# A change to a kernel

A Trainium2 kernel in raw Bass. Each change is traced through the code before it is run; then its result is given, and at the end why.

## The inputs

From the reference program:

~~~python
D_MODEL = 1024
BATCH = 1
SEQ = 512
DEPTH = 2
MIX_WIDTH = D_MODEL
MLA_WIDTH = D_MODEL // 2
SGU_WIDTH = D_MODEL // 4
POOL_WIDTH = D_MODEL // 4
MLA_HEADS = 4
V_HEAD = MLA_WIDTH // MLA_HEADS
QK_NOPE = 64
QK_ROPE = 32
QK_HEAD = QK_NOPE + QK_ROPE
Q_LORA = D_MODEL // 4
KV_LORA = D_MODEL // 8
ROPE_THETA = 10000.0
Q_BLOCK = 128
SGU_HEADS = 4
SGU_HEAD_DIM = SGU_WIDTH // SGU_HEADS
CHUNK = 128
POOL_WINDOWS = (2, 4, 8, 16)
POOL_GROUPS = len(POOL_WINDOWS)
POOL_GROUP_DIM = POOL_WIDTH // POOL_GROUPS
IN_WIDTH = Q_LORA + KV_LORA + QK_ROPE + 2 * SGU_WIDTH + POOL_WIDTH
FFN_HIDDEN = -(-8 * D_MODEL // (3 * 256)) * 256
EPS = 1e-6
HG_HEADS = 4
HG_HEAD_DIM = 128
HG_DIM = HG_HEADS * HG_HEAD_DIM
GLA_HEADS = 4
GLA_DK = 64
GLA_DV = 128
GLA_KDIM = GLA_HEADS * GLA_DK
GLA_VDIM = GLA_HEADS * GLA_DV
GLA_RANK = 16
GLA_TAU = 16.0
LA_CHUNK = 64
NSA_HEADS = 8
NSA_KV_GROUPS = 2
NSA_REP = NSA_HEADS // NSA_KV_GROUPS
NSA_DH = 64
NSA_DIM = NSA_HEADS * NSA_DH
SLC_BLK = 64
def setup_inputs(seed=0):
    out = dict(first_inputs(seed))
    for name, value in second_inputs(seed + 1).items():
        if name != "x":
            out[name + "_2"] = value
    return out
def setup_inputs(seed=0):
    import zlib
    import numpy as np
    out = dict(_drawn_inputs(seed))
    spreads = {}
    factors = {'g_mix_norm': 3.57,
     'g_q_lat': 8.0,
     'g_kv_lat': 4.229,
     'g_q_head': 7.56,
     'g_k_head': 8.0,
     'g_sgu_v': 26.944,
     'b_spatial': 8.0,
     'g_out_mla': 6.026,
     'g_out_sgu': 8.0,
     'g_out_pool': 8.0,
     'g_ffn_norm': 6.457,
     'norm1_g_2': 4.216,
     'hg_lb_2': 8.0,
     'hg_norm_g_2': 44.994,
     'gla_b_2': 4.319,
     'gla_norm_g_2': 43.733,
     'cmp_pos_k_2': 157.688,
     'cmp_pos_v_2': 123.098,
     'cmp_w1_k_2': 10.016,
     'cmp_w2_k_2': 9.751,
     'norm2_g_2': 19.251,
     'final_norm_g_2': 25.788,
     'cmp_w1_v_2': 2.724}
    for name, (base, spread) in spreads.items():
        noise = np.random.default_rng([zlib.crc32(name.encode()), seed]).standard_normal(out[name].shape)
        drawn = base * np.exp(spread * noise) if base else spread * noise
        out[name] = __import__('jax').numpy.asarray(drawn.astype(out[name].dtype))
    for name, factor in factors.items():
        out[name] = (out[name] * factor).astype(out[name].dtype)
    return out
~~~

## The kernel

This version passes the check below. Parts that the changes do not touch are left out, as marked.

~~~python
import math
from contextlib import ExitStack
import numpy as np
import concourse.bass as bass
from concourse import mybir
F32 = mybir.dt.float32
F32R = mybir.dt.float32r
I32 = mybir.dt.int32
U32 = mybir.dt.uint32
ACT = mybir.ActivationFunctionType
ALU = mybir.AluOpType
AX_X = mybir.AxisListType.X
P = 128
T = 512
# ... lines 15 to 33 left out
def columns(spec):
    out, at = {}, 0
    for name, n in spec:
        out[name] = slice(at, at + n)
        at += n
    return out, at
CONST, NCONST = columns([
# ... lines 41 to 53 left out
    def __init__(self, sem, per, start=0):
        self.sem, self.per, self.start = sem, per, start
    def __call__(self, n, k):
        return self.sem, n * self.per + (self.start + k)
def build(nc, xT, pos, wstream, params, const, outT):
    ctx = ExitStack()
    with ctx:
# ... lines 61 to 90 left out
        bank = [ctx.enter_context(nc.psum_tensor(f"bank{i}", [P, T], F32)) for i in range(8)]
# ... lines 92 to 117 left out
        TURN0 = [(PT0[g[0]], sum(NT - st for st in g) * P) for g in TURNS]
        sq = view(W0 + 5120, 2, T)
        m1 = {name: view(at, *dims) for name, at, dims in [
# ... lines 121 to 129 left out
        m2 = {}
        at = 0
        for name, dims in [("hq", (4, T)), ("hk", (4, T)), ("hlf", (4, T)), ("hv", (NT, T)), ("hy", (4, T)),
                           ("gq", (2, T)), ("gk", (2, T)), ("glf", (2, T)), ("gv", (NT, T)), ("gy", (4, T)),
                           ("nv", (NT, 256)), ("gate", (NT, 24)), ("hid", (126,)), ("kc", (62,)), ("vc", (128,)),
                           ]:
            m2[name] = view(at, *dims)
            at += int(np.prod(dims))
        assert at <= W0, at
        m2["nq"] = view(0, 4, T)
# ... lines 140 to 145 left out
        nprobT = [view(W0 + 5120, 1280), view(6144, 1280)]
# ... lines 147 to 166 left out
        branch_raw = [m2[name][:, c, :] for name in ("hy", "gy", "nq") for c in range(4)]
# ... lines 168 to 189 left out
        EARLY = 6
        OWN = ZS + EARLY - BY_SCALAR
        MERGE = [("gate", n) for n in range(EARLY, 12)] + [("branch", n) for n in range(6)] + \
# ... lines 193 to 305 left out
        ns_t = later(at_t, 48)
        ns_o = later(at_o, 32)
        ns_od = later(lat_n, 16)
# ... lines 309 to 351 left out
        mg_c = later(mx_sd, EARLY + 1)
# ... lines 353 to 362 left out
        no_y = signal("nsa_out_copied", 4)
# ... lines 364 to 379 left out
        def raw_block(i):
            return m2["nq"][:, i - 1, :] if 1 <= i < 5 else {0: m2["ck"][:, 0, :], 5: m2["ks"][:, 0, :], 6: raw_kw}[i]
        def lin_value(head, s):
            v = m2["hv"] if head < 4 else m2["gv"]
            return v[:, s, (head % 4) * P:(head % 4 + 1) * P]
        def lin_gate(head):
            return (m2["hy"] if head < 4 else m2["gy"])[:, head % 4, :]
        def pair(w):
            return w // 2, w % 2
        def steps_of(w):
            return [step for step in range(NT * w + 2 if w else 0, NT * w + 6) if step < 8 * NT]
        def pair_bank(step, e):
            return bank[2 + 2 * (step % 2) + e]
        def halves(a, m, which):
            return a.rearrange("p (g two m) -> p g two m", two=2, m=m)[:, :, which, :]
        def ends(a, m, which):
            v = a.rearrange("p (g two m) -> p g two m", two=2, m=m)[:, :, which, m - 1:m]
            return v.broadcast_to([P, T // (2 * m), m])
        def compact(a, m):
            return a.rearrange("p (g m) -> p g m", m=m)
        def diagonal(s):
            flat = ST[s].rearrange("p a b -> p (a b)")
            return [flat[:, 640 * i:640 * i + P] for i in range(NT)]
        def diag4(s):
            off = W0 + 2048 * s
            return arena[:, off:off + 2560].rearrange("p (a b) -> p a b", b=640)[:, :, 0:P]
        Y = {}
        order = [("hi", 4, 0), ("gv", 4, 4), ("nv", 2, 8), ("low", 1, 10), ("hf", 4, 11),
                 ("gdec", 2, None), ("hq", 4, 15), ("hog", 4, 19), ("gog", 4, 23), ("gk", 2, 27), ("gq", 2, 29),
                 ("nq", 4, 31), ("nkc", 1, 35), ("nks", 1, 36), ("nkw", 1, 37), ("nvc", 1, 38)]
        for name, n, tile in order:
            for i in range(n):
                Y[name, i] = (len(Y), tile)
        YKEYS = list(Y)
        YN = 41
        FILLERS = YKEYS[BEFORE:]
        FILL = {}
        for u in range(6):
            levels = (0, 1, 3, 4, 5, 6, 7, 8) if u < 4 else (1, 2, 3, 4, 5, 6, 7, 8)
            FILL |= {(u, v): (FILLERS[2 * u + n // 4], n % 4) for n, v in enumerate(levels)}
        def tile_of(key):
            return Y[key][1] + key[1]
        def split_done(l, s):
            if BY_SCALAR <= s < ZS + EARLY:
                return w2_l(l, 2 * (s - BY_SCALAR) + 2)
            return w2_split(l, s + 1 if s < ZS else s + 1 - OWN)
        def stream_tile(s):
            return s if s < ZS else GATE_TILE[s - ZS]
# ... lines 428 to 434 stand in the diff
            if i < 2:
                return mg_mm(l, EARLY - 1 + i)
            kind, n = MERGE[i - 2]
            return mg_mm(l, n + 1) if kind == "gate" else br_mm(l, 2 * n + 2)
        def cmp_bank(hd):
            return bank[(2, 0)[hd % 2]]
        def y_bank(g):
            return bank[(g + 1) % 3 if g < BEFORE else g % 2]
        def pv_bank(head):
            return bank[(7, 2)[head % 2]]
        def tile_in(l, base, per, t):
            return slot[t % RING], l * (16 * per // RING) + 16 * ((base + t) // RING + 1)
        FREE1 = [(w1_split, k + 1) for k in range(6)] + [(z_mm, 9), (z_mm, 16)] + \
                [(w1_split, 7 + k) for k in range(4 + ND)] + ["pad"]
        FREE2 = [(w2_split, k + 1) for k in range(BY_SCALAR)] + [(w2_l, 2 * k + 2) for k in range(ZS - BY_SCALAR)]
        for t in range(39, 49):
            FREE2.append((ch_mm, HIDDEN_TILE.index(t) + 1) if t in HIDDEN_TILE else
                         (w2_l, 2 * (ZS - BY_SCALAR + GATE_TILE.index(t)) + 2))
        FREE2 += [(w2_split, BY_SCALAR + i + 1) for i in range(NMERGE + ND)]
        assert len(FREE1) == MIX1_TILES and len(FREE2) == MIX2_TILES, (len(FREE1), len(FREE2))
        @block.sync
        def _(sp):
            def load(t, r):
                sp.dma_start(ring[:, r, :],
                             wstream[bass.ds(t, 1)].rearrange("a p n -> p (a n)")).then_inc(slot[r], 16)
            def params_in(n):
                sp.dma_start(par[:, :], params[bass.ds(n, 1)].rearrange("a p n -> p (a n)")).then_inc(s_par.sem, 16)
            def layer(l, nf, base, per, free):
                mix = len(free)
                def wait_product(t):
                    if t < 0:
                        sp.wait_ge(*w_split(nf, t + 1))
                    elif t < mix:
                        if free[t] == "pad":
                            sp.wait_ge(*tile_in(l, base, per, t))
                        else:
                            sem, k = free[t]
                            sp.wait_ge(*sem(l, k))
                    else:
                        sp.wait_ge(*w_split(nf, t - mix + 1))
                for t in range(RING, mix + 2 * RING):
                    wait_product(t - RING)
                    load(l * per + (base + t), t % RING)
                sp.wait_ge(*f_ready(nf, ND))
# ... lines 479 to 483 left out
            def next_layer(nf, at):
                for t in range(RING):
                    sp.wait_ge(*w_split(nf, t - RING + 1))
                    load(at + t, t)
# ... lines 488 to 512 left out
        def _(pe):
            def product(out, lhsT, rhs, start=True, stop=True):
                return pe.matmul(out, lhsT, rhs, start=start, stop=stop)
            ALL = slice(0, P)
            def token_sums(b, parts):
                for m in range(NT):
                    for i, (a, rows) in enumerate(parts):
                        last = product(b[:, m:m + 1], a[rows, m * P:m * P + P], C("ones", rows)[:, 0:1],
# ... lines 521 to 532 left out
            def spread_heads(b, r, first, n):
                rows = P // n
                for m in range(NT):
                    for e in range(n):
                        col = 4 * m + first + e
                        last = product(b[rows * e:rows * e + rows, m * P:m * P + P],
                                       r[:, col:col + 1].broadcast_to([P, rows]), C("ident"))
                return last
            def block_product(out, pair_, k, hi, lo, start, stop):
                ks = slice(k * P, k * P + P)
                product(out, pair_[0][:, ks], hi, start, False)
                product(out, pair_[0][:, ks], lo, False, False)
                return product(out, pair_[1][:, ks], hi, False, stop)
            def token_tile(pair_, blocks, cols, outs, coming=None):
                for n, k in enumerate(blocks):
# ... lines 548 to 551 left out
                    for m in range(NT):
                        ts = slice(m * P, m * P + P)
                        product(outs[m], u_hi[k][:, ts], pair_[0][:, ws], k == 0 and m % per_bank == 0, False)
                        product(outs[m], u_hi[k][:, ts], pair_[1][:, ws], False, False)
                        last = product(outs[m], u_lo[k][:, ts], pair_[0][:, ws], False,
                                       k == ND - 1 and m % per_bank == per_bank - 1)
                return last
            def halves_product(out, w, k, hi, lo, start, stop):
                ks = slice(k * P, k * P + P)
                product(out, w_hi[:, w, ks], hi, start, False)
                product(out, w_hi[:, w, ks], lo, False, False)
                return product(out, w_lo[:, w, ks], hi, False, stop)
# ... lines 564 to 632 left out
            def mixer1(l):
# ... lines 634 to 636 left out
                def dense(g, s, blocks=range(ND)):
                    if 0 in blocks:
                        pe.wait_ge(*w1_split(l, s + 1 if g else 0))
                        z_wait(g)
                    for k in blocks:
# ... lines 642 to 646 left out
                    if ND - 1 in blocks:
# ... lines 648 to 654 left out
                def lat_sum(i):
                    blocks = ((0, 1), (2,))[i]
                    pe.wait_ge(*z_sq(l, blocks[-1] + 1))
                    token_sums(bank[3 + i], [(m1["sqlat"][:, c, :], ALL) for c in blocks]).then_inc(lat_ss.sem, 1)
# ... lines 659 to 661 left out
                def head_sum(i):
                    pe.wait_ge(*hd_sq(l, (3, 5)[i]))
                    parts = ((0, 0), (1, 1), (2, 2)) if i == 0 else ((3, 0), (4, 1))
                    for m in range(NT):
                        for n, (c, ind) in enumerate(parts):
                            last = product(bank[6][:, 4 * m:4 * m + 4], m1["hsq"][:, c, m * P:m * P + P],
                                           C("ind")[:, 4 * ind:4 * ind + 4], n == 0, n == len(parts) - 1)
                    last.then_inc(hd_ss.sem, 1)
                def rotate(i):
                    pe.wait_ge(*hd_n(l, 3 * i + 3))
                    product(bank[(5, 3)[i]][:, :], C("rot1"), (qx, kx)[i][:, 2, :]).then_inc(hd_rot.sem, 1)
# ... lines 673 to 689 left out
                for i in range(3):
                    z_wait(6 + i)
                    for c in range(2):
                        at = c * 384 + i * P
                        last = product(bank[(6 + i) % 3][:, :], ring[:, 6 % RING, at:at + P], m1["qlat"][:, c, :],
# ... lines 695 to 698 left out
                for i in range(2):
                    z_wait(9 + i)
                    product(bank[(9 + i) % 3][:, :], ring[:, 7 % RING, i * P:i * P + P], m1["kvlat"])\
                        .then_inc(z_mm.sem, 1)
                def value(m):
                    g = (11, 12, 14, 15)[m]
                    z_wait(g)
                    product(bank[g % 3][:, :], m1["kvlat"][:, m * P:m * P + P],
# ... lines 707 to 729 left out
                def score_pair(w):
                    for t in range(NT):
# ... lines 732 to 736 left out
                        for e in range(2):
                            rows = slice(64 * e, 64 * e + 64)
                            product(outs[e], qx[rows, w, t * P:t * P + P], kx[rows, w, 0:n], True, False)
                        for e in range(2):
                            rows = slice(32 * (2 * w + e), 32 * (2 * w + e) + 32)
                            last = product(outs[e], qx[rows, 2, t * P:t * P + P], kx[rows, 2, 0:n], False, True)
                        last.then_inc(at_s.sem, 1)
                def turn_pair(w, g):
                    if g == 0:
                        pe.wait_ge(*at_c(l, w + 1))
                    for e in range(2):
# ... lines 748 to 750 left out
                        for st in TURNS[g]:
                            at = PT0[st] - TURN0[g][0]
                            for t in range(st, NT):
                                off = PS0[t] + st * P
                                last = pe.transpose(bank[e][:, at + (t - st) * P:at + (t - st + 1) * P],
                                                    nprob[w][e][:, off:off + P], C("ident"))
                        last.then_inc(at_t.sem, 1)
                def pooled(b):
# ... lines 759 to 761 left out
                    product(pool_bank(b)[:, :], par[:, PAR1["w_pool"]][:, b * P:b * P + P],
                            m1["win_m"][:, b, :]).then_inc(pl_mm.sem, 1)
                def pv_pair(w):
# ... lines 765 to 767 left out
                    for st in (0, 1, 3, 2):
                        if w and st == 3:
                            pooled(1)
                        pe.wait_ge(*at_o(l, 6 * w + 2 * (0, 1, 2, 1)[st] + 2))
                        for e in range(2):
                            c = (2 * w + e) * P
                            last = product(bank[2 + e][:, st * P:T], m1["V"][:, st, c:c + P],
                                           aprobT[e][:, PT0[st]:PT0[st] + (NT - st) * P], st == 0, st == 2)
# ... lines 776 to 785 left out
                def gated(b):
                    for hh in range(2):
                        hd = 2 * b + hh
                        for m in range(NT):
                            last = product(bank[4 + b][64 * hh:64 * hh + 64, m * P:m * P + P],
# ... lines 791 to 820 left out
                def out_part(j, part, b):
                    blocks = ((4, 5, 6, 7), (0, 1, 2, 3))[part]
                    for k in blocks:
                        last = block_product(b[:, :], weights1(10 + j), k, mix_hi[k], mix_lo[k],
                                             k == blocks[0], k == blocks[-1])
# ... lines 826 to 847 left out
            def mixer2(l):
                def project(key, part=None):
# ... lines 850 to 854 left out
                    if name == "gdec":
                        pe.wait_ge(*y_out(l, Y["low", 0][0] + 1))
                        last = product(b[:, :], par[0:16, PAR2["w_gla"]][:, i * P:i * P + P], ropec[0:16, :])
                    elif name in ("hi", "gv"):
# ... lines 859 to 864 left out
                    elif name == "nv":
# ... lines 866 to 871 left out
                    else:
# ... lines 873 to 878 left out
                        for k in range(ND) if part is None else (2 * part, 2 * part + 1):
# ... lines 880 to 882 left out
                            product(out, hi_[:, ks], h_hi[:, k, :], k == 0, False)
                            product(out, hi_[:, ks], h_lo[:, k, :], False, False)
                            last = product(out, lo_[:, ks], h_hi[:, k, :], False, k == ND - 1)
                    if part in (None, 3):
                        last.then_inc(y_mm.sem, 1)
                for key in YKEYS[:BEFORE]:
# ... lines 889 to 891 left out
                    elif key == ("hi", 2):
                        norm_spread(2 * l + 4)
                    elif key == ("hf", 0):
                        pe.wait_ge(*y_out(l, Y["low", 0][0] + 1))
                        for m in range(NT):
                            last = product(bank[3][:, m * 24:(m + 1) * 24], ropes[32:56, m * P:m * P + P],
# ... lines 898 to 900 left out
                for u, q, k, lf, heads in LIN:
                    for v in range(10):
# ... lines 903 to 920 left out
                        elif v == 8:
# ... lines 922 to 926 left out
                        for n, (to, ks_, qs) in enumerate(parts):
                            for g, (head, lo, hi) in enumerate(heads):
                                i = product(bank[3 + (group + g) % 4][:, to], kv[lo:hi, ks_], qv[lo:hi, qs])
# ... lines 930 to 946 left out
                def rotation(i):
# ... lines 948 to 951 left out
                    product(rotation_bank(i)[:, :], C("rot2"), raw_block(i)).then_inc(rp_mm.sem, 1)
                def hidden(n):
# ... lines 954 to 956 left out
                    elif n == 2:
# ... lines 958 to 961 left out
                    for p in range(8 * (n % 2), 8 * (n % 2) + 8):
                        at = p % 8 * 2 * (T // 16) + p // 8
                        last = product(b[:, 0:3 * NCMP], ring[:, t % RING, (p % 8) * P:(p % 8) * P + P],
                                       data[:, :, at:at + NCMP], p == 0, p == 15)
                    last.then_inc(ch_mm.sem, 1)
                def early_gate(r, blocks=range(ND)):
                    if 0 in blocks:
                        pe.wait_ge(*split_done(l, ZS + r))
                        if r >= 2:
                            pe.wait_ge(*mg_c(l, r - 1))
                        elif r == 1:
                            pe.wait_ge(*lo_o(l, 7))
                    for k in blocks:
                        last = halves_product(bank[6 + r % 2][:, :], r % 2, k, h_hi[:, k, :], h_lo[:, k, :],
                                              k == 0, k == ND - 1)
                    if ND - 1 in blocks:
# ... lines 978 to 993 left out
                for i in range(4):
                    for g in range(2):
                        last = product(bank[5][32 * i:32 * i + 32, g * 64:g * 64 + 64], m2["hid"][:, 62 + g * 31:94 + g * 31],
# ... lines 997 to 1004 left out
                product(bank[4][:, 0:62], par[:, PAR2["w2_k"]], m2["hid"][:, 0:62]).then_inc(cc_mm.sem, 1)
                early_gate(2, range(4, ND))
                def cmp_scores(p):
                    if p:
                        pe.wait_ge(*cs_m(l, 2 * p))
                    for t in range(NT):
                        for e in range(2):
                            rows, g = slice(64 * e, 64 * e + 64), p // 2
                            last = product(cmp_bank(e)[:, t * NCMP:(t + 1) * NCMP],
                                           m2["nq"][rows, p, t * P:t * P + P],
                                           m2["kc"][rows, g * NCMP:(g + 1) * NCMP])
                            if t == NT - 1:
                                last.then_inc(cs_mm.sem, 1)
                def cmp_turn(p):
                    pe.wait_ge(*cs_p(l, p + 1))
                    for hd in (2 * p, 2 * p + 1):
                        if hd >= 2:
                            pe.wait_ge(*cs_o(l, hd - 1))
                        for t in range(NT):
                            last = pe.transpose(bank[4 + hd % 2][0:NCMP, t * P:t * P + P],
                                                cm[p % 2][:, hd % 2, t * NCMP:(t + 1) * NCMP], C("ident"))
                        last.then_inc(cs_t.sem, 1)
                pe.wait_ge(*cc_o(l, 2))
                pe.wait_ge(*rp_o(l, 8))
                cmp_scores(0)
                cmp_scores(1)
                early_gate(3)
                early_gate(4, range(4))
                cmp_turn(0)
                cmp_scores(2)
                cmp_turn(1)
                cmp_scores(3)
                early_gate(4, range(4, ND))
                early_gate(5)
                cmp_turn(2)
                cmp_turn(3)
                pe.wait_ge(*mg_c(l, EARLY))
                pe.wait_ge(*rp_o(l, 16))
                def pair_scores(steps):
                    for step in steps:
                        w, t = step // NT, step % NT
                        j, win = pair(w)
                        keys = (m2["ks"], m2["kw"])[win]
                        if step >= 2:
                            pe.wait_ge(*ns_m(l, step - 1))
                        for e in range(2):
                            rows = slice(64 * e, 64 * e + 64)
                            last = product(pair_bank(step, e)[:, 0:(t + 1) * P], m2["nq"][rows, j, t * P:t * P + P],
                                           keys[rows, j // 2, 0:(t + 1) * P])
                        last.then_inc(ns_s.sem, 1)
                def pair_turn(w, g):
                    if not 0 <= w < 8:
                        return
# ... lines 1058 to 1094 stand in the diff
                        last.then_inc(ns_v.sem, 1)
                def lin_spread(hd):
                    if hd >= 4:
                        pe.wait_ge(*lo_n(l, hd - 3))
                    spread(bank[2 + hd % 4], four(lo_rstd, hd)).then_inc(lo_rs.sem, 1)
                def merge_gate(i, n, blocks=range(ND)):
# ... lines 1101 to 1110 stand in the diff
                                              k == 0, k == ND - 1)
                    if ND - 1 in blocks:
                        last.then_inc(mg_mm.sem, 1)
                def merge_branches(i, n):
                    pe.wait_ge(*w2_split(l, BY_SCALAR + i + 1))
                    for r in (2 * n, 2 * n + 1):
                        if r < 3:
                            pe.wait_ge(*lo_n(l, 8))
                            pe.wait_ge(*yb_r(l, 4 * r + 4))
                        else:
                            pe.wait_ge(*br_m(l, r - 2))
                        for c in range(4):
                            y = 4 * (r % 3) + c
                            last = halves_product(branch_bank(r)[:, :], i % 2, 4 * (r % 2) + c, branch_hi[y],
                                                  branch_lo[y], c == 0, c == 3)
                        last.then_inc(br_mm.sem, 1)
                pe.wait_ge(*cs_o(l, 8))
                pair_scores(steps_of(0))
                merge_gate(0, EARLY, range(4))
                for w in range(1, 9):
                    steps = steps_of(w)
                    pair_scores(steps[0:2])
                    pair_turn(w - 2, 1)
                    pair_turn(w - 2, 2)
                    if w == 1:
                        merge_gate(0, EARLY, range(4, ND))
                    if w == 8:
                        pe.wait_ge(*ns_m(l, 32))
                        pe.wait_ge(*lo_rc(l, 1))
                        for hd in range(4):
                            lin_spread(hd)
                    pair_pv(w - 2, (0, 1, 3, 2))
                    pair_scores(steps[2:4])
                    pair_turn(w - 1, 0)
                for g, part in enumerate(((0, 1, 2), (3, 4, 5), (6, 7))):
                    if g > 0:
                        pair_turn(7, g)
                    merge_gate(1, EARLY + 1, part)
                pair_pv(7, (0, 1, 3, 2))
                for hd in range(4, 8):
                    lin_spread(hd)
                for i, (kind, n) in enumerate(MERGE):
                    if kind == "branch":
                        merge_branches(i, n)
                    elif i > 1:
# ... lines 1156 to 1158 left out
            def lin_pv(l, head):
# ... lines 1160 to 1166 left out
                for st in range(NT):
                    last = product(pv_bank(head)[:, st * P:T], lin_value(head, st), ST[head % 2][:, st, st * P:T],
                                   st == 0, st == NT - 1)
# ... lines 1170 to 1183 left out
        def _(po):
# ... lines 1185 to 1192 left out
            def mixer1(l):
                for s in range(10 + ND):
# ... lines 1195 to 1198 left out
                    elif 4 <= s < 8:
                        po.wait_ge(*z_mm(l, s - 1))
                    elif s in (8, 9):
# ... lines 1202 to 1204 left out
                    elif s in (10, 11):
# ... lines 1206 to 1208 left out
                    elif s >= 12:
# ... lines 1210 to 1219 left out
            def mixer2(l):
                def split(s, it=0, clear=None):
# ... lines 1222 to 1227 left out
                    elif 4 <= s < 17:
                        po.wait_ge(*y_mm(l, s - 1))
                    elif s >= 17:
                        po.wait_ge(y_mm.sem, l * y_mm.per + it * 6 + (y_mm.start + s + 1))
                    halves(ring[:, s % RING, :], weights2(s), w2_h, l * w2_h.per + it * 6 + (w2_h.start + s + 1), w2_split)
                def split_merge(i):
# ... lines 1234 to 1237 left out
                    elif i == 2:
# ... lines 1239 to 1253 left out
            def ffn(l, nf, base, mix, per):
                def split(s, it=0):
# ... lines 1256 to 1260 left out
                    elif s < 2 * FB + 2:
# ... lines 1262 to 1296 left out
        def _(sc):
# ... lines 1298 to 1302 left out
            def front(n, nf, first=False):
                if not first:
                    sc.wait_ge(*s_par(nf, 16))
                for j in range(ND):
# ... lines 1307 to 1309 left out
                    elif j % 2 == 0:
# ... lines 1311 to 1314 left out
                    sc.activation(bank[j][:, :], x[:, j, :], ACT.Copy, scale=g)
                    sc.activation(u_hi[j], x[:, j, :], ACT.Copy, scale=g).then_inc(u_h.sem, 1)
# ... lines 1317 to 1321 left out
            def ffn(n, nf, gains, nsq):
                for j in range(ND):
                    sc.wait_ge(*x_ready(n, j + 1))
                    sc.activation(h_hi[:, j, :], x[:, j, :], ACT.Copy, scale=gains[:, j:j + 1]).then_inc(h_h.sem, 1)
# ... lines 1326 to 1329 left out
                sc.activation(rstd[:, 0, :], bank[6][:, :], ACT.Copy).then_inc(n_rp.sem, 1)
# ... lines 1331 to 1337 left out
            def mixer1(l):
# ... lines 1339 to 1341 left out
                def copy_z(g, dst, square=None, rows=ALL, done=None):
# ... lines 1343 to 1345 left out
                    sc.activation(dst, z_bank(g)[:, :], ACT.Copy).then_inc(z_out.sem, 1)
# ... lines 1347 to 1354 left out
                for b in range(2):
# ... lines 1356 to 1358 left out
                    sc.activation(m1["v"][:, 2 * b:2 * b + 2, :].rearrange("p a b -> p (a b)"), bank[1 + b][:, :],
                                  ACT.Copy).then_inc(z_out.sem, 1)
# ... lines 1361 to 1378 left out
                for m in range(NT):
                    sc.activation(m1["v"][:, m, :], m1["v"][:, m, :], ACT.Copy, scale=sg_rstd[:, m:m + 1])\
# ... lines 1381 to 1390 left out
                def copy_pair(w, g):
                    at, n = TURN0[g]
                    if w and g == 0:
                        sc.wait_ge(*at_v(l, 1))
                    for e in range(2):
                        sc.wait_ge(*at_t(l, 6 * w + 2 * g + e + 1))
                        sc.activation(aprobT[e][:, at:at + n], bank[e][:, 0:n], ACT.Copy).then_inc(at_o.sem, 1)
# ... lines 1398 to 1400 left out
                def out_high(c):
                    sc.activation(mix_hi[c], bank[2 + c % 2][:, :], ACT.Copy, scale=par[:, PAR1["g_out"]][:, c:c + 1])\
# ... lines 1403 to 1418 left out
                for b in range(2):
# ... lines 1420 to 1422 left out
                    sc.activation(mix[:, 6 + b, :], pool_bank(b)[:, :], ACT.Copy, scale=col).then_inc(pl_o.sem, 1)
# ... lines 1424 to 1436 left out
                for c in range(4, ND):
                    sc.wait_ge(*mx_n(l, c - 3))
                    sc.activation(mix_hi[c], mix[:, c, :], ACT.Copy).then_inc(wo_h.sem, 1)
# ... lines 1440 to 1442 left out
                sc.activation(rstd[:, 1, :], bank[5][:, :], ACT.Copy).then_inc(mx_c.sem, 1)
            def mixer2(l):
                def copy_out(key):
# ... lines 1446 to 1448 left out
                    if name in ("hi", "gv"):
                        sc.wait_ge(*y_mm(l, 4 if name == "hi" else 8))
                        src = bank[i + (0 if name == "hi" else 4)]
                        sc.activation(m2["hv" if name == "hi" else "gv"][:, i, :], src[:, :], ACT.Copy,
                                      scale=rstd4[:, i:i + 1]).then_inc(y_out.sem, 1)
                        return
                    if name == "nv":
                        sc.wait_ge(*y_mm(l, 10))
                        for m in (2 * i, 2 * i + 1):
                            last = sc.activation(m2["nv"][:, m, :], bank[i][:, (m % 2) * 256:(m % 2) * 256 + 256],
                                                 ACT.Copy, scale=rstd4[:, m:m + 1])
# ... lines 1460 to 1465 left out
                    elif name == "low":
                        sc.activation(ropes[32:56, :], b[32:56, :], ACT.Sigmoid)
                        last = sc.activation(ropec[0:16, :], b[0:16, :], ACT.Copy)
                    elif name == "gdec":
# ... lines 1470 to 1472 left out
                    elif name in ("hq", "hog", "gog"):
                        last = sc.activation(m2[{"hq": "hq", "hog": "hy", "gog": "gy"}[name]][:, i, :], b[:, :], ACT.Silu)
                    elif name in ("gq", "nq"):
                        last = sc.activation(m2[name][:, i, :], b[:, :], ACT.Copy, scale=0.125)
                    else:
# ... lines 1478 to 1481 left out
                        if name == "nvc":
                            last = sc.activation(by_residue(dst), by_token(b[:, :]), ACT.Copy)
                        else:
                            last = sc.activation(dst, b[:, :], ACT.Copy)
                    last.then_inc(y_out.sem, 1)
                def high(n, half):
# ... lines 1488 to 1493 left out
                    sc.activation(weights2(s)[0][:, c], ring[:, t % RING, c], ACT.Copy).then_inc(w2_a.sem, 1)
                def gate_copy(r):
                    sc.wait_ge(*mg_mm(l, r + 1))
                    sc.activation(m2["sig0"][:, r, :], bank[6 + r % 2][:, :], ACT.Copy).then_inc(mg_c.sem, 1)
                norm_std(2 * l + 4)
                for j in range(ND):
                    sc.wait_ge(*hn(l, j + 1))
                    sc.activation(h_hi[:, j, :], low_part[:, j, :], ACT.Copy).then_inc(hh_t.sem, 1)
# ... lines 1502 to 1504 left out
                sc.activation(m2["gate"].rearrange("p m n -> p (m n)"), bank[3][:, 0:NT * 24], ACT.Copy)
# ... lines 1506 to 1535 left out
                def out_sum(hd):
                    sc.wait_ge(*lo_ss(l, hd + 1))
                    sc.activation(four(lo_var, hd), pv_bank(hd)[:, 0:NT], ACT.Copy).then_inc(lo_o.sem, 1)
# ... lines 1539 to 1573 left out
                sc.activation(lo_std, lo_var, ACT.Sqrt, bias=eps(ALL), scale=1 / P).then_inc(lo_sd.sem, 1)
                def cmp_hidden(kv):
                    b = bank[5 - kv]
                    sc.wait_ge(*ch_mm(l, 2 * kv + 2))
                    sc.activation(small[:, 40 + kv:41 + kv], b[:, 2 * NCMP:2 * NCMP + 1], ACT.Copy).then_inc(ch_b.sem, 1)
                    sc.wait_ge(*ch_b(l, kv + 1))
                    sc.activation(m2["hid"][:, 62 * (1 - kv):62 * (1 - kv) + 62], b[:, 0:62], ACT.Gelu_apprx_tanh,
                                  bias=small[:, 40 + kv:41 + kv]).then_inc(ch_g.sem, 1)
                def cmp_exp(p):
                    sc.wait_ge(*cs_d(l, p + 1))
                    sc.activation(cm[p % 2], cm[p % 2], ACT.Exp).then_inc(cs_e.sem, 1)
                def cmp_copy(hd):
                    sc.wait_ge(*cs_t(l, hd + 1))
                    rows = slice(32 * (hd % 4), 32 * (hd % 4) + NCMP)
                    sc.activation(m2["cmpT"][rows, hd // 4, :], bank[4 + hd % 2][0:NCMP, :], ACT.Copy).then_inc(cs_o.sem, 1)
                gate_copy(0)
                cmp_hidden(0)
                high(12, 0)
                high(12, 1)
                gate_copy(1)
                sc.wait_ge(*cc_mm(l, 1))
                sc.activation(m2["vc"], bank[5][:, 0:P], ACT.Copy).then_inc(cc_o.sem, 1)
                cmp_hidden(1)
                high(13, 0)
                high(13, 1)
                sc.wait_ge(*cc_mm(l, 2))
                sc.activation(m2["kc"], bank[4][:, 0:62], ACT.Copy).then_inc(cc_o.sem, 1)
                gate_copy(2)
                cmp_exp(0)
                cmp_exp(1)
                high(14, 0)
                high(14, 1)
                gate_copy(3)
                for hd in range(2):
                    cmp_copy(hd)
                high(15, 0)
                high(15, 1)
                for hd in range(2, 4):
                    cmp_copy(hd)
                cmp_exp(2)
                gate_copy(4)
                cmp_exp(3)
                gate_copy(5)
                for hd in range(4, 8):
# ... lines 1618 to 1624 stand in the diff
                            sc.wait_ge(*ns_m(l, NT * w + t + 1))
                            for e in range(2):
                                c = 8 * (w % 2) + 4 * e + t
                                p_ = nprob[w % 3][e][:, PS0[t]:PS0[t] + (t + 1) * P]
                                last = sc.activation(p_, p_, ACT.Exp, bias=small[:, c:c + 1], scale=-1.0,
                                                     accum_out=small[:, 16 + c:17 + c])
                            last.then_inc(ns_e.sem, 1)
                    if w == 1:
                        sc.wait_ge(*mg_mm(l, EARLY + 1))
                        sc.activation(gate_raw, gate_bank(EARLY)[:, :], ACT.Copy).then_inc(mg_c.sem, 1)
                    if 1 <= w < 9:
                        if w >= 2:
                            sc.wait_ge(*ns_v(l, w - 1))
                        if w >= 3 and w % 2 == 1:
                            pair_out((w - 3) // 2)
                        for g in range(2):
                            at, n = TURN0[g]
                            for e in range(2):
                                sc.wait_ge(*ns_t(l, 6 * (w - 1) + 2 * g + e + 1))
                                sc.activation(nprobT[e][:, at:at + n], bank[6 + e][:, 0:n], ACT.Copy)\
                                    .then_inc(ns_o.sem, 1)
                pair_out(3)
                for n in range(EARLY + 1):
                    sc.wait_ge(*mg_c(l, n + 1))
                    raw, out = (m2["sig0"][:, n, :],) * 2 if n < EARLY else (gate_raw, m2["sig"][:, 0, :])
                    sc.activation(out, raw, ACT.Sigmoid).then_inc(mg_s.sem, 1)
                sc.wait_ge(*mg_s(l, EARLY + 1))
                for c in range(12):
                    sc.wait_ge(*(lo_n(l, c + 1) if c < 8 else no_y(l, c - 7)))
                    sc.activation(branch_hi[c], branch_raw[c], ACT.Copy).then_inc(yb_h.sem, 1)
                def gate_out(n):
                    sc.wait_ge(*mg_mm(l, n + 1))
                    if n >= 2 * EARLY:
                        sc.wait_ge(*br_m(l, n - 5))
                    sc.activation(m2["sig"][:, n % 6, :], gate_bank(n)[:, :], ACT.Sigmoid).then_inc(mg_s.sem, 1)
                def merged_high(j):
                    sc.wait_ge(*br_a(l, 2 * j + 2))
                    sc.activation(m_hi[j], m2["m"][:, j, :], ACT.Copy).then_inc(wo_h.sem, 1)
                for n in range(EARLY + 1, 24):
                    gate_out(n)
                    if n == 17:
                        for j in range(4):
                            merged_high(j)
                    elif n == 20:
# ... lines 1669 to 1693 left out
        def _(ve):
# ... lines 1695 to 1726 left out
            def ffn(n, nf, last=False):
# ... lines 1728 to 1752 left out
                for j in range(ND):
# ... lines 1754 to 1757 left out
                    elif last and j > 1:
# ... lines 1759 to 1966 left out
            def mixer2(l):
# ... lines 1968 to 1999 left out
                def place(v, group0, heads):
                    for n, (hd, _, _) in enumerate(heads):
# ... lines 2002 to 2009 left out
                        at = CONST["ident"].start + v * P
                        if v == 0:
                            mask = cst[:, at:at + P].unsqueeze(1).broadcast_to([P, NT, P])
                            last = mul(diag4(hd % 2), b[:, :].rearrange("p (a b) -> p a b", a=NT), mask)
                        elif v < 8:
                            m = 1 << (v - 1)
                            n = P // (2 * m)
                            mask = cst[:, at:at + P].rearrange("p (g two m) -> p g two m", two=2, m=m)[:, :, 1, :]
# ... lines 2018 to 2022 left out
                        elif v == 8:
# ... lines 2024 to 2100 left out
                def rope(i):
# ... lines 2102 to 2111 left out
                    if 1 <= i < 5:
                        add(m2["nq"][:, i - 1, :], ropec, ropes).then_inc(rp_o.sem, 1)
# ... lines 2114 to 2141 left out
                    mul(cm_rec, cm_rec, C("validcmp").unsqueeze(1).broadcast_to([P, 2, NT])).then_inc(cs_n.sem, 1)
                    ve.wait_ge(*cs_n(l, 4 * p + 3))
                    mul(cm_rec, cm_rec, gates[:, 2 * p:2 * p + 2, :, 0]).then_inc(cs_n.sem, 1)
                    ve.wait_ge(*cs_n(l, 4 * p + 4))
                    mul(c, c, per_tile(cm_rec)).then_inc(cs_p.sem, 1)
                rope(0)
                lows(11)
                for i in range(1, 5):
                    rope(i)
                ve.wait_ge(*lo_sd(l, 1))
                ve.reciprocal(lo_rstd, lo_std).then_inc(lo_rc.sem, 1)
                ve.memset(mask[:, 0:3 * P], 0.0).then_inc(ns_z.sem, 1)
                ve.tensor_copy(mask[:, 3 * P:4 * P], C("negdiag")).then_inc(ns_z.sem, 1)
                lows(12)
                rope(5)
                lows(13)
                cmp_shift(0)
                cmp_shift(1)
                cmp_norm(0)
                lows(14)
                cmp_norm(1)
                rope(6)
                cmp_shift(2)
                lows(15)
                cmp_shift(3)
                cmp_norm(2)
                cmp_norm(3)
                def pair_scale(w):
                    j, win = pair(w)
                    ve.wait_ge(*ns_e(l, NT * (w + 1)))
                    c = 8 * (w % 2)
                    inv = small[:, 32 + c:40 + c]
                    ve.reciprocal(inv, small[:, 16 + c:24 + c]).then_inc(ns_w.sem, 1)
                    ve.wait_ge(*ns_w(l, 2 * w + 1))
                    inv2 = inv.rearrange("p (e m) -> p e m", e=2)
                    mul(inv2, inv2, gates[:, 2 * j:2 * j + 2, :, 1 + win]).then_inc(ns_w.sem, 1)
                    ve.wait_ge(*ns_w(l, 2 * w + 2))
                    for e in range(2):
                        for t in range(NT):
                            v = nprob[w % 3][e][:, PS0[t]:PS0[t] + (t + 1) * P]
                            last = ve.tensor_scalar(v, v, small[:, 32 + c + 4 * e + t:33 + c + 4 * e + t], None, ALU.mult)
                    last.then_inc(ns_c.sem, 1)
                def last_turned(w):
                    at, n = TURN0[2]
# ... lines 2186 to 2193 stand in the diff
                        pair_scale(w - 1)
                    for step in steps_of(w):
                        ws, t = step // NT, step % NT
                        ve.wait_ge(*ns_s(l, step + 1))
                        if ws >= 3 and t == 0:
                            ve.wait_ge(*ns_t(l, 6 * (ws - 2)))
                        ve.memset(small[:, 60 + t:61 + t], 0.0)
                        for e in range(2):
                            c = 8 * (ws % 2) + 4 * e + t
                            n = (t + 1) * P
                            last = ve.tensor_tensor_reduce(
                                nprob[ws % 3][e][:, PS0[t]:PS0[t] + n], pair_bank(step, e)[:, 0:n],
                                mask[:, 4 * P - n:4 * P], op0=ALU.add, op1=ALU.min, scale=-1.0, scalar=3e38,
                                accum_out=small[:, c:c + 1])
                        last.then_inc(ns_m.sem, 1)
                        if w >= 2 and step == NT * w + 3:
                            last_turned(w - 2)
                    if w == 8:
                        last_turned(6)
                last_turned(7)
                for hd in range(8):
                    ve.wait_ge(*lo_rs(l, hd + 1))
                    y = lin_gate(hd)
                    mul(y, y, bank[2 + hd % 4][:, :]).then_inc(lo_n.sem, 1)
                for c in range(12):
                    ve.wait_ge(*yb_h(l, c + 1))
                    ve.tensor_tensor(branch_lo[c], branch_raw[c], branch_hi[c].bitcast(F32), ALU.subtract)\
                        .then_inc(yb_r.sem, 1)
                def merged_low(j):
                    ve.wait_ge(*wo_h(l + LAYERS, j + 1))
                    ve.tensor_tensor(m_lo[j], m2["m"][:, j, :], m_hi[j].bitcast(F32), ALU.subtract)\
                        .then_inc(wo_r.sem, 1)
                for r in range(24):
                    j, b = r // 3, r % 3
                    sig = m2["sig0" if r < EARLY else "sig"][:, r % 6, :]
                    m = m2["m"][:, j, :]
                    out = (m, ropec, ropes)[b]
                    ve.wait_ge(*mg_s(l, r + 1))
                    ve.wait_ge(*br_mm(l, r + 1))
                    mul(out, sig, branch_bank(r)[:, :]).then_inc(br_m.sem, 1)
                    if b > 0:
                        ve.wait_ge(*br_m(l, r + 1))
                        if b == 2:
                            ve.wait_ge(*br_a(l, 2 * j + 1))
# ... lines 2238 to 2243 left out
                    elif r == 21:
# ... lines 2245 to 2317 left out
def constants(hg_lb):
# ... lines 2319 to 2325 left out
    for m in range(P):
        if m % 64 < 8:
            rot[m + 8, m] = -1
        elif m % 64 < 16:
# ... lines 2330 to 2332 left out
    for m in range(P):
        at = m % 32
        rot[m - at + (at + 16) % 32, m] = -1 if at < 16 else 1
# ... lines 2336 to 2396 left out
def stream2(w_in, w1_k, w1_v, branches, w_out, gate, up, down):
    sizes = dict(hq=512, hf=512, hi=512, hog=512, gq=256, gk=256, gv=512, glr=16, gog=512, nq=512, nkc=128,
                 nvc=128, nks=128, nvs=128, nkw=128, nvw=128, ngate=24, mgate=3072)
    s, at = {}, 0
    for name, n in sizes.items():
        s[name] = w_in[:, at:at + n]
        at += n
# ... lines 2404 to 2407 left out
    out += [column_tiles(s[n]) for n in ("hf", "hq", "hog", "gog", "gk", "gq", "nq", "nkc", "nks", "nkw", "nvc")]
# ... lines 2409 to 2475 left out
~~~

## The check

Each version is built for the chip and then run in the instruction-level simulator with its race detector on. The run must end, and the outputs must be finite and agree with the reference within bounds. A version can fail by a data race, a semaphore race, a deadlock, NaN or inf, wrong values, a read of memory that it has not written, or a refusal by the build. The simulator fills memory that was never written with NaN and refuses most reads of bytes that still belong to an earlier tile.

## Change 1, to the kernel above

~~~diff
--- before.py
+++ after.py
@@ -428,7 +428,11 @@
         def rotation_bank(i):
             return bank[(0, 1, 3, 2, 0, 1, 3)[i]]
         def gate_bank(n):
-            return bank[1] if n == EARLY else bank[(0, 6, 7)[(n - EARLY - 1) % 3]]
+            return bank[1] if n < EARLY + 2 else bank[(6, 7, 0)[(n - EARLY - 2) % 3]]
+        def turn_bank(w, g, e):
+            if g == 2 and w < 7:
+                return bank[1][:, e * 2 * P:(e + 1) * 2 * P]
+            return bank[6 + e]
         def branch_bank(r):
             return bank[3 + r % 3]
         def merge_freed(l, i):
@@ -1058,37 +1062,38 @@
                     if g == 0:
                         pe.wait_ge(*ns_c(l, w + 1))
                     for e in range(2):
-                        if g > 0:
+                        if g == 2 and w == 0:
+                            pe.wait_ge(*mg_c(l, EARLY + 1))
+                        elif g == 2 and w < 7:
+                            pe.wait_ge(*ns_od(l, 2 * w))
+                        elif g > 0:
                             pe.wait_ge(*ns_o(l, 4 * w + 2 * g + e - 1))
                         elif w > 0:
-                            pe.wait_ge(*ns_od(l, 2 * w - 1 + e))
+                            pe.wait_ge(*ns_o(l, 4 * w - 1 + e))
                         for st in TURNS[g]:
                             at = PT0[st] - TURN0[g][0]
                             for t in range(st, NT):
                                 off = PS0[t] + st * P
-                                last = pe.transpose(bank[6 + e][:, at + (t - st) * P:at + (t - st + 1) * P],
+                                last = pe.transpose(turn_bank(w, g, e)[:, at + (t - st) * P:at + (t - st + 1) * P],
                                                     nprob[w % 3][e][:, off:off + P], C("ident"))
                         last.then_inc(ns_t.sem, 1)
                 def pair_pv(w, blocks):
                     if not 0 <= w < 8:
                         return
                     j, win = pair(w)
-                    if win == 0 and 0 in blocks:
-                        if j == 1:
-                            pe.wait_ge(*mg_c(l, EARLY + 1))
-                        elif j >= 2:
-                            pe.wait_ge(*no_y(l, j - 1))
+                    if win == 0 and 0 in blocks and j > 0:
+                        pe.wait_ge(*no_y(l, j))
                     at = 128 * win + 64 * (j // 2)
                     for st in blocks:
                         pe.wait_ge(*(ns_od(l, 2 * w + 2) if st == 2 else ns_o(l, 4 * w + 2 * (st > 0) + 2)))
                         for e in range(2):
-                            last = product(bank[j % 2][64 * e:64 * e + 64, st * P:T], m2["nv"][:, st, at:at + 64],
+                            last = product(bank[0][64 * e:64 * e + 64, st * P:T], m2["nv"][:, st, at:at + 64],
                                            nprobT[e][:, PT0[st]:PT0[st] + (NT - st) * P], win == 0 and st == 0, False)
                     if win and 2 in blocks:
                         for e in range(2):
                             hd = 2 * j + e
                             rows = slice(32 * (hd % 4), 32 * (hd % 4) + NCMP)
-                            last = product(bank[j % 2][64 * e:64 * e + 64, :],
+                            last = product(bank[0][64 * e:64 * e + 64, :],
                                            m2["vc"][rows, (j // 2) * 64:(j // 2) * 64 + 64],
                                            m2["cmpT"][rows, hd // 4, :], False, True)
                     if 2 in blocks:
@@ -1101,10 +1106,12 @@
                     if 0 in blocks:
                         pe.wait_ge(*w2_split(l, BY_SCALAR + i + 1))
                         if n == EARLY + 1:
-                            pe.wait_ge(*no_y(l, 3))
+                            pe.wait_ge(*ns_od(l, 14))
                         elif EARLY + 1 < n < EARLY + 4:
                             pe.wait_ge(*ns_od(l, 16))
-                        elif n >= EARLY + 4:
+                        elif n == EARLY + 4:
+                            pe.wait_ge(*no_y(l, 4))
+                        elif n > EARLY + 4:
                             pe.wait_ge(*mg_s(l, n - 2))
                     for k in blocks:
                         last = halves_product(gate_bank(n)[:, :], i % 2, k, h_hi[:, k, :], h_lo[:, k, :],
@@ -1618,7 +1625,7 @@
                     cmp_copy(hd)
                 def pair_out(j):
                     sc.wait_ge(*ns_v(l, 2 * j + 2))
-                    sc.activation(m2["nq"][:, j, :], bank[j % 2][:, :], ACT.Copy).then_inc(no_y.sem, 1)
+                    sc.activation(m2["nq"][:, j, :], bank[0][:, :], ACT.Copy).then_inc(no_y.sem, 1)
                 for w in range(10):
                     if w < 8:
                         for t in range(NT):
@@ -2186,8 +2193,8 @@
                     if w:
                         ve.wait_ge(*ns_v(l, w))
                     for e in range(2):
-                        ve.wait_ge(*ns_t(l, 6 * w + 5 + e))
-                        ve.tensor_copy(nprobT[e][:, at:at + n], bank[6 + e][:, 0:n]).then_inc(ns_od.sem, 1)
+                        ve.wait_ge(*ns_t(l, 6 * w + (6 if w < 7 else 5 + e)))
+                        ve.tensor_copy(nprobT[e][:, at:at + n], turn_bank(w, 2, e)[:, 0:n]).then_inc(ns_od.sem, 1)
                 ve.wait_ge(*ns_z(l, 2))
                 for w in range(9):
                     if w >= 1:
~~~

### Trace

1. The diff, hunk by hunk.
- `gate_bank`: gates 6 and 7 use bank 1; gates 8, 9, 10, 11, … cycle through banks 6, 7, 0. New `turn_bank`: for g = 2, w < 7 it gives bank 1 columns 0:256 (e = 0) and 256:512 (e = 1), otherwise `bank[6 + e]`.
- `pair_turn`: new waits on `mg_c`, `ns_od`, `ns_o`; the transposes write `turn_bank`.
- `pair_pv`: every j accumulates in bank 0; the entry wait is `no_y(l, j)`.
- `merge_gate`: new waits for n = 7 (`ns_od` 14), n = 10 (`no_y` 4); n > 10 keeps its wait (`mg_s` n − 2).
- `pair_out`: ScalarE reads bank 0.
- `last_turned`: waits `ns_t` 6w + 6 for w < 7 and reads `turn_bank(w, 2, e)`.

2. Width of the half bank. `TURNS` is left out. From `6 * w + 2 * (0, 1, 2, 1)[st] + 2` in `pv_pair`, st = 0 is group 0, st = 1 and 3 are group 1, st = 2 is group 2. Widths are 4·128 = 512, (3 + 1)·128 = 512, 2·128 = 256. Group 2 writes columns 0:128 and 128:256 of a 256-column view, so both e fit in bank 1, and `[:, 0:n]` with n = 256 matches. The operands stay fp32 PSUM for TensorE and VectorE, and the VectorE copy has a single PSUM input.

3. Counter meaning. `ns_t` counts 6w + 2g + e + 1. `ns_o` counts 4w + 2g + e + 1 for g = 0, 1. `ns_od` counts 2w + e + 1. Each has one incrementing engine, so a value names one instruction. `ns_v` reaches w + 1 after `pair_pv(w)`, and `no_y` reaches j + 1 after `pair_out(j)`.

4. Bank 1 during the loop. Can TensorE write one half while VectorE reads the other? The Trainium skill's page "PSUM — Partial Sum Buffer" states that two engines in one bank and quadrant collide even at disjoint columns, so the whole bank needs ordering.
- w = 0: `pair_turn(0, 2)` waits `mg_c(l, EARLY + 1)` = 7, the ScalarE copy of gate 6 out of bank 1 (six `gate_copy` calls, then `gate_raw`). VectorE waits `ns_t` 6, after both halves.
- w = 3: TensorE waits `ns_od` 6, both copies of `last_turned(2)`; VectorE waits `ns_t` 24.
- w = 6: TensorE waits `ns_od` 12; VectorE waits `ns_t` 42.
Writes and reads of bank 1 alternate, each behind a completed increment. Transposes into one bank overwrite and accumulate nothing; gate 6 finished its group at loop trip 1.

5. Banks 6 and 7. Turn (w, 0, e) waits `ns_o` 4w − 1 + e = 4(w − 1) + 2 + e + 1, ScalarE's copy of (w − 1, g = 1, e) from `bank[6 + e]`. For w = 1 that is 3 and 4; for w = 7 it is 27 and 28. For w − 1 ≤ 6 no group 2 data lands in banks 6 and 7, so that copy is the last reader. Turn (w, 1, e) waits 4w + 1 + e, the g = 0 copy. Turn (7, 2, e) takes the `g > 0` branch: 31 + e, the (7, 1, e) copy. `last_turned(7)` waits 47 + e and reads only `bank[6 + e]`, a different bank from the one still being written.

6. `nprobT` reuse. VectorE's group 2 write still follows `ns_v(l, w)`, and ScalarE's writes for turn w follow `ns_v(l, w)` through `ns_v(l, w - 1)` at loop index w + 1. `pair_pv` still waits `ns_od` 2w + 2 and `ns_o`. Nothing here moved.

7. Bank 0 as the single accumulator. `pair_pv(2)` (j = 1) waits `no_y` 1, the copy `pair_out(0)`; `pair_pv(4)` waits 2; `pair_pv(6)` waits 3. `pair_out(j)` waits `ns_v` 2j + 2, the end of the win = 1 half. The start flag at win = 0, st = 0 writes all 512 columns on partitions 64e:64e + 64, two quadrants per e, so e = 1 leaves e = 0's bits alone. No other matmul enters bank 0 inside the loop. j = 0 used bank 0 already, after `cs_m` waits in `cmp_scores`; the last `cs_m` reader lines are left out and unchanged. The dropped `mg_c` wait guarded bank 1 and now sits in `pair_turn`.

8. Can the new waits form a cycle?
- `no_y` 1: TensorE asks at trip 4. ScalarE issues `pair_out(0)` at its w = 3, after exps needing `ns_m` 16 and `ns_v` 2. `ns_v` 2 comes at TensorE trip 3; steps 14, 15 are scored in trip 3 (`steps_of(3)` = 14…17). VectorE reaches step 15 after `last_turned(0)` and waits `ns_t` 6 at step 12, done in trip 2. All are earlier than trip 4.
- `no_y` 3 at trip 8: ScalarE w = 7 needs `ns_m` 32 and `ns_v` 6; steps 30, 31 and `pair_pv(5)` are in trip 7. VectorE needs `last_turned(4)`, turned in trip 6.
- `mg_c` 7 at trip 2: ScalarE w = 1 needs `ns_m` 8 and `mg_mm` 7, both fed by trip 1.
- `ns_o` 4w − 1 + e at the end of trip w + 1: `pair_pv(w − 1)` in the same trip already waited `ns_o` 4(w − 1) + 4 = 4w, so it is met.
- `ns_od` 2w: `pair_pv(w − 1)` of the previous trip waited that same value.
- `ns_t` 6w + 6 on VectorE: turn (w, 2) needs only `ns_od` 2w or `mg_c`, not this copy.
No cycle appears in these chains.

9. Gate 7 in bank 1. It starts after trip 8 and waits `ns_od` 14, both copies of `last_turned(6)`, the last readers of bank 1. Its accumulation is split in three parts with turns (7, 1) and (7, 2) between; those go to banks 6 and 7, because `turn_bank` excludes w = 7, so no transpose clears bank 1's bits mid-group. `gate_out(7)` waits `mg_mm` 8. No later gate uses bank 1.

10. Later gates. n = 8 → bank 6, n = 9 → bank 7, both behind `ns_od` 16. n = 10 → bank 0, behind `no_y` 4 = `pair_out(3)`, which needs only `ns_v` 8. n = 11 → bank 6 waits `mg_s` 9; `mg_s` reaches n + 1 after gate n, so 9 is the sigmoid of gate 8, bank 6. n = 13 → bank 0 waits 11, gate 10. n = 23 → (23 − 8) % 3 = 0, bank 6, waits 21, gate 20, (12 % 3 = 0) bank 6. `branch_bank` uses 3 to 5 and `lin_spread` 2 to 5, disjoint from these. Users of banks 0, 1, 6, 7 after the merge are left out; `merged_low(7)` and `br_mm` depend on `mg_s` 24 through the VectorE loop.

11. Weighing. No fault was found in the printed lines: widths fit, every reused bank has a wait on its last reader, and the waits admit an order. The riskiest new access is the shared bank 1, where VectorE's copy of one half could meet TensorE's transpose into the other; `ve.wait_ge(*ns_t(l, 6 * w + (6 if w < 7 else 5 + e)))` and `pe.wait_ge(*ns_od(l, 2 * w))` close it. The version is expected to pass.

Verdict before the run: it passes the check (chance of passing: 85 in 100).

### Result

The version passed the check.

## Why change 1 passed

A near version failed with a data race:

~~~text
PsumBankConflict: PSUM bank conflict (core 0): DVE READ(bank1) and the earlier PE WRITE(bank1) both use PSUM bank 1, partitions 0-31, and nothing orders them: the earlier instruction is PE instruction #6338 and engine DVE is only synchronized with PE instructions through #6336.
Prior Instruction I-5389 :  PE Matmult out=[dt.float32@bank1_set+384:[[512, 128], [1, 128]]] in=[dt.float32@cst_set:[[2873, 128], [1, 128]], dt.float32@arena_set+21152:[[34304, 128], [1, 128]]] start_tensor_calc=True stop_tensor_calc=True is_transpose=True tile_size=(128, 128) tile_position=(0, 0)  update:S[attention_block_turned]++1
[cut]
~~~

From that version to this one:

~~~diff
--- before.py
+++ after.py
@@ -2194,5 +2194,5 @@
                         ve.wait_ge(*ns_v(l, w))
                     for e in range(2):
-                        ve.wait_ge(*ns_t(l, 6 * w + 5 + e))
+                        ve.wait_ge(*ns_t(l, 6 * w + (6 if w < 7 else 5 + e)))
                         ve.tensor_copy(nprobT[e][:, at:at + n], turn_bank(w, 2, e)[:, 0:n]).then_inc(ns_od.sem, 1)
                 ve.wait_ge(*ns_z(l, 2))
~~~

The riskiest place is bank 1, where `turn_bank` puts both group 2 results for w < 7: e = 0 in columns 0:256, e = 1 in columns 256:512. The deciding rule is in the Trainium skill's page "PSUM — Partial Sum Buffer": two engines in one bank and quadrant collide even at disjoint columns. The line that keeps it is `ve.wait_ge(*ns_t(l, 6 * w + (6 if w < 7 else 5 + e)))`: both copies follow the last e = 1 transpose. In the other direction `pe.wait_ge(*ns_od(l, 2 * w))` holds the next turn until both copies end.

The near version waited `6 * w + 5 + e`, so the e = 0 copy followed only count 6w + 5. Its message shows the gap: DVE was synchronized through PE #6336, and the unordered write is #6338, two instructions later, a transpose at `bank1_set+384` (256 + 128, the second e = 1 block) that increments `attention_block_turned`. The message names the reader only as a DVE read of bank 1. The one line that differs changes only the wait of the e = 0 `tensor_copy` in `last_turned`, since e = 1 waits 6w + 6 in both versions.

That same wait stood in the original kernel, where the copies read `bank[6 + e]`, one bank per e. On a chip the collision would likely raise an error or corrupt the read (not run).

The trace in hindsight. The forecast was right. Step 4 decided it: it applied the whole-bank rule to bank 1 and checked `ns_t` 6, 24, 42 against `mg_c` 7 and `ns_od` 6, 12; step 11 named the line the near version lacked. One clause of step 10 is false: `br_mm` does not depend on `mg_s` 24. The last branch product (r = 23) waits `br_m` 21, which follows `mg_s` 21; it is `br_m` 24, on VectorE, that follows `mg_s` 24. Step 2 inferred the left-out `TURNS` from `pv_pair`; the near message's write at `bank1_set+384`, 128 columns wide, agrees with 256 columns per e. Step 7 (the `cs_m` readers of bank 0 before j = 0) and step 10 (users of banks 0, 1, 6, 7 after the merge) rested on left-out lines; the pass settles both for the simulator only.

To carry over. When a change moves two results from separate PSUM banks into column halves of one bank, and the second is written without a wait for the read of the first, as here, check that each reader waits for the last matmul into the whole bank, not only its own half, and that the next writer waits for all readers.
